# A change to a kernel

A Trainium2 kernel in Tile. Each change is traced through the code before it is run; then its result is given, and at the end why.

## The inputs

From the reference program:

~~~python
D_MODEL = 1024
BATCH = 1
SEQ = 256
DEPTH = 1
CHUNK = 64
HG_HEADS = 8
HG_DK = 64
HG_DV = 64
HG_WIDTH = HG_HEADS * HG_DK
CONV_WIDTH = 512
CONV_K = 3
N_BRANCH = 2
PEER_HEADS = 8
PEER_NKEYS = 128
PEER_N = PEER_NKEYS * PEER_NKEYS
PEER_QDIM = 256
PEER_HALF = PEER_QDIM // 2
PEER_TOPK = 16
PEER_BLOCK = 128
EPS = 1e-6
IN_SPLITS = [HG_WIDTH] * 4 + [CONV_WIDTH] * 3 + [N_BRANCH * D_MODEL]
IN_COLS = sum(IN_SPLITS)
DEPTH_2 = 2
HEAD_DIM = 64
SB_HEADS = 8
SB_WIDTH = SB_HEADS * HEAD_DIM
POOL_WINDOWS = (2, 4, 8, 16)
POOL_WIDTH = D_MODEL // 2
POOL_GROUP = POOL_WIDTH // len(POOL_WINDOWS)
EVEN_IN = 3 * SB_WIDTH + POOL_WIDTH
EVEN_MIX = SB_WIDTH + POOL_WIDTH
MOBA_HEADS = D_MODEL // HEAD_DIM
MOBA_WIDTH = MOBA_HEADS * HEAD_DIM
MOBA_BLOCK = 256
MOBA_TOPK = 3
MOBA_QCHUNK = 16
Q_BLOCK = 128
D_FF = 2816
N_EVEN = (DEPTH_2 + 1) // 2
N_ODD = DEPTH_2 // 2
RMS_EPS = 1e-6
_drawn_inputs = setup_inputs
def setup_inputs(seed=0):
    out = dict(first_inputs(seed))
    for name, value in second_inputs(seed + 1).items():
        if name != "x":
            out[name + "_2"] = value
    return out
def setup_inputs(seed=0):
    import zlib
    import numpy as np
    out = dict(_drawn_inputs(seed))
    spreads = {}
    factors = {'hg_lb_logits': 3.942, 'hg_out_norm_g': 3.575, 'norm_ffn_g': 2.842}
    for name, (base, spread) in spreads.items():
        noise = np.random.default_rng([zlib.crc32(name.encode()), seed]).standard_normal(out[name].shape)
        drawn = base * np.exp(spread * noise) if base else spread * noise
        out[name] = __import__('jax').numpy.asarray(drawn.astype(out[name].dtype))
    for name, factor in factors.items():
        out[name] = (out[name] * factor).astype(out[name].dtype)
    return out
~~~

## The kernel

This version passes the check below. Parts that the changes do not touch are left out, as marked.

~~~python
from contextlib import ExitStack
import numpy as np
import concourse.bacc as bacc
import concourse.bass as bass
import concourse.tile as tile
from concourse import mybir
from concourse.bass_utils import run_bass_kernel_spmd
F32 = mybir.dt.float32
F32R = mybir.dt.float32r
I32 = mybir.dt.int32
U32 = mybir.dt.uint32
U8 = mybir.dt.uint8
AF = mybir.ActivationFunctionType
ALU = mybir.AluOpType
AX = mybir.AxisListType
PSUM = bass.MemoryType.PSUM
DRAM = bass.MemoryType.DRAM
P = 128
D = 1024
T = 256
KD = D // P
EPS = 1e-6
CB = 8
LEVELS = (1, 2, 4, 8, 16, 32)
NKEYS = 128
PH = 8
TOPK = 16
FF = 22
NBLOCKS = 5220
NCHUNK = -(-NBLOCKS // CB)
GAINS = ("norm_mix_g", "norm_ffn_g", "norm_ffn1_2_0", "norm_mix_2_0", "norm_ffn2_2_0",
         "norm_ffn1_2_1", "norm_mix_2_1", "norm_ffn2_2_1", "norm_final_2", "norm_final_g")
VCOLS = {n: i * KD for i, n in enumerate(GAINS)}
_c = len(GAINS) * KD
for _n, _w in (("lb", 8), ("hg_g", 4), ("conv", 12), ("pscale", 4)):
    VCOLS[_n] = _c
    _c += _w
NV = _c
class Net:
    def __init__(self, tc, A, out):
        self.tc, self.nc, self.A, self.out = tc, tc.nc, A, out
        self.order = []
        self.raws, self.splits = {}, {}
        self.c = -1
        self.hooks = []
        self.sides = []
        self.norm_pending = False
        self.nz = 0
        self.sums = {}
        self.ssum1 = None
    RA, SA = 4, 2
    def load_chunk(self, i):
        if i in self.raws or i >= NCHUNK:
            return
        t = self.rawp.tile([P, CB * P], F32, name="raw")
        self.nc.sync.dma_start(t, self.A["w"][i])
        self.raws[i] = t
    def split_chunk(self, i):
        if i in self.splits or i >= NCHUNK:
            return
        self.load_chunk(i)
        raw = self.raws[i]
        hi = self.splitp.tile([P, CB * P], F32R, name="whi")
        lo = self.splitp.tile([P, CB * P], F32R, name="wlo")
        self.nc.scalar.copy(hi, raw)
        self.nc.vector.tensor_tensor(lo, raw, hi, op=ALU.subtract)
        self.splits[i] = (hi, lo)
        self.splits.pop(i - 8, None)
    def boundary(self, c):
        self.c = c
        for i in range(c, c + self.SA + 1):
            self.split_chunk(i)
        for i in range(c + self.SA, c + self.SA + self.RA):
            self.load_chunk(i)
        if self.nz < 64 and c >= 4:
            self.zero_fill()
        self.run_hooks(c)
        for s in list(self.sides):
            s[2] += s[1]
            while s[2] > 0:
                cost = next(s[0], "end")
                if cost == "end":
                    self.sides.remove(s)
                    break
                s[2] -= 1 if cost is None else cost
    def run_hooks(self, c):
        while self.hooks and self.hooks[0][0] <= c:
            self.hooks.pop(0)[1]()
    def hook(self, c, fn):
        self.hooks.append((c, fn))
    def side(self, g, n=1):
        self.sides.append([g, n, 0])
    def drain_sides(self):
        for s in self.sides:
            for _ in s[0]:
                pass
        self.sides = []
    def blk(self, name, k, m, n=1):
        i = len(self.order)
        if n > 1:
            assert i % n == 0
        c, o = divmod(i, CB)
        if o == 0:
            self.boundary(c)
        for j in range(n):
            self.order.append((name, k, m + j))
        hi, lo = self.splits[c]
        return hi[:, o * P:(o + n) * P], lo[:, o * P:(o + n) * P]
    def mm3(self, out, name, k, m, xh, xl, start, stop):
        wh, wl = self.blk(name, k, m)
        mm = self.nc.tensor.matmul
        mm(out, wh, xh, start=start, stop=False, skip_group_check=True)
        mm(out, wh, xl, start=False, stop=False, skip_group_check=True)
        mm(out, wl, xh, start=False, stop=stop, skip_group_check=True)
    def pair(self, specs, xh=None, xl=None, nk=KD, pool=None):
        xh = self.xh if xh is None else xh
        xl = self.xl if xl is None else xl
        ps = (pool or self.acc).tile([P, 2, T], F32, name="acc" if pool is None else "sm")
        for k in range(nk):
            for i, (name, m) in enumerate(specs):
                self.mm3(ps[:, i, :], name, k, m, xh[:, k, :], xl[:, k, :],
                         k == 0 and i == 0, k == nk - 1)
        return ps
    def tokmajor(self, name, m):
        mm = self.nc.tensor.matmul
        pss = [self.acc.tile([P, 512], F32, name="acc") for _ in range(2)]
        for k in range(KD):
            wh, wl = self.blk(name, k, m, 4)
            for t in range(2):
                xh = self.xh[:, k, t * P:(t + 1) * P]
                xl = self.xl[:, k, t * P:(t + 1) * P]
                mm(pss[t], xh, wh, start=(k == 0), stop=False)
                mm(pss[t], xh, wl, start=False, stop=False)
                mm(pss[t], xl, wh, start=False, stop=(k == KD - 1))
        return pss
    def units(self, us):
        for mm, ev in us:
            ps = mm()
            if self.norm_pending:
                self.norm_pending = False
                self.norm_stat()
                def fin(ps=ps, ev=ev):
                    self.norm_bcast()
                    ev(ps)
                self.hook(self.c + 2, fin)
            else:
                ev(ps)
    def pairs(self, specs, ev):
        return [((lambda s=s: self.pair(s)), (lambda ps, i=i: ev(i, ps))) for i, s in enumerate(specs)]
    def norm_k(self, k, gcol):
        nc = self.nc
        g = self.vec[:, gcol + k:gcol + k + 1]
        xk = self.x[:, k, :]
        nc.scalar.activation(self.xh[:, k, :], xk, AF.Copy, scale=g)
        nc.vector.scalar_tensor_tensor(self.xl[:, k, :], xk, g, self.xh[:, k, :],
                                       op0=ALU.mult, op1=ALU.subtract)
        self.ssum = self.stat_k(k, "ssum", nc.gpsimd)
        self.norm_pending = True
    def stat_k(self, k, name, eng):
        nc = self.nc
        if k == 0:
            self.sums[name] = self.sqp.tile([P, T], F32, name=name, bufs=1)
            nc.scalar.activation(self.sums[name], self.x[:, k, :], AF.Square)
        else:
            sq = self.sqp.tile([P, T], F32, name="sq")
            nc.scalar.activation(sq, self.x[:, k, :], AF.Square)
            eng.tensor_tensor(self.sums[name], self.sums[name], sq, op=ALU.add)
        return self.sums[name]
    def mid_k(self, k):
        self.ssum1 = self.stat_k(k, "ssum1", self.nc.vector)
        g = VCOLS["norm_final_g"] + k
        self.nc.vector.tensor_scalar(self.x[:, k, :], self.x[:, k, :], self.vec[:, g:g + 1], None,
                                     op0=ALU.mult)
    def rsqrt(self, v, w, scale, mul=None):
        nc = self.nc
        s = self.small.tile([P, 4, 16], F32, name="rs")
        a, y, z, r = (s[:, i, :w] for i in range(4))
        nc.vector.tensor_scalar(a, v, scale, EPS if mul is None else 0.0, op0=ALU.mult, op1=ALU.add)
# ... lines 179 to 188 left out
    def norm_stat(self):
        nc = self.nc
        ps = self.sm.tile([P, 512], F32, name="sm")
# ... lines 192 to 205 left out
    def bcast(self, ps, c):
        for t in range(2):
            self.nc.tensor.matmul(ps[:, t * P:(t + 1) * P], c[:, t:t + 1].to_broadcast([P, P]),
                                  self.ident, start=True, stop=True, skip_group_check=True)
    def norm_bcast(self):
        nc = self.nc
        ps = self.sm.tile([P, 2, T], F32, name="sm")
# ... lines 213 to 215 left out
        self.R = self.sqp.tile([P, T], F32, name="R", bufs=1)
        nc.vector.tensor_copy(self.R, ps[:, 0, :])
        self.R2 = self.R[:, None, :].to_broadcast([P, 2, T])
        if self.Rc1 is not None:
            r1 = self.sqp.tile([P, T], F32, name="ssum1", bufs=1)
            nc.vector.tensor_copy(r1, ps[:, 1, :])
            for k in range(KD):
                nc.gpsimd.tensor_tensor(self.x[:, k, :], self.x[:, k, :], r1, op=ALU.mult)
    def mulR(self, out, ps):
        self.nc.vector.tensor_tensor(out, ps, self.R2, op=ALU.mult)
    def split(self, hi, lo, src):
        self.nc.scalar.copy(hi, src)
        self.nc.vector.tensor_tensor(lo, src, hi, op=ALU.subtract)
    def open_acc(self):
        self.accs = [self.acc.tile([P, 2, T], F32, name="acc") for _ in range(4)]
    def acc_mm(self, name, k, m, sl, start, stop):
        self.mm3(self.accs[m // 2][:, m % 2, :], name, k, m, sl[0], sl[1],
                 start and m % 2 == 0, stop)
    def finish(self, i, alpha, gcol):
        s = slice(2 * i, 2 * i + 2)
        self.nc.vector.scalar_tensor_tensor(self.x[:, s, :], self.accs[i], alpha, self.x[:, s, :],
                                            op0=ALU.mult, op1=ALU.add)
        for m in (2 * i, 2 * i + 1):
            if gcol is None:
                self.ssum = self.stat_k(m, "ssum", self.nc.gpsimd)
            else:
                if gcol == VCOLS["norm_ffn1_2_0"]:
                    self.mid_k(m)
                self.norm_k(m, gcol)
    def out_tail(self, name, ks, sl, first, alpha, gcol):
        for i in range(KD // 2):
            for j, k in enumerate(ks):
                for m in (2 * i, 2 * i + 1):
                    self.acc_mm(name, k, m, sl(k), first and j == 0, j == len(ks) - 1)
            self.finish(i, alpha, gcol)
    def run(self, first=0, last=99):
        nc, tc = self.nc, self.tc
        pool = tc.tile_pool
        with pool(name="base", bufs=1) as base, pool(name="sqp", bufs=2) as self.sqp, \
# ... lines 255 to 260 left out
            A = self.A
            self.x = base.tile([P, KD, T], F32, name="x")
            self.xh = base.tile([P, KD, T], F32R, name="xh")
            self.xl = base.tile([P, KD, T], F32R, name="xl")
            self.vec = base.tile([P, NV], F32, name="vec")
            self.ident = base.tile([P, P], F32, name="ident")
            self.ones = base.tile([P, 1], F32, name="ones")
            self.mhalf = base.tile([P, 16], F32, name="mhalf")
            self.zero = base.tile([P, 256], F32, name="zero")
            self.G = dram.tile([NKEYS * NKEYS * T, 1], F32, name="G")
            nc.gpsimd.dma_start(self.vec, A["vec"])
            for k in range(KD):
                nc.scalar.dma_start(self.x[:, k, :], A["x"][k * P:(k + 1) * P, :])
            nc.gpsimd.dma_start(self.ident, A["ident"])
# ... lines 275 to 277 left out
            for i in range(self.RA):
                self.load_chunk(i)
            g0 = VCOLS[GAINS[first]]
            for k in range(KD):
                self.norm_k(k, g0)
            stages = [
                lambda g: self.mixer1(g), lambda g: self.peer(g),
                lambda g: self.ffn("a0", g), lambda g: self.even(g), lambda g: self.ffn("b0", g),
                lambda g: self.ffn("a1", g), lambda g: self.odd(g), lambda g: self.ffn("b1", g)]
            for i, st in enumerate(stages):
                if i > last:
                    break
                if i < first:
                    continue
                nxt = None if i == len(stages) - 1 else VCOLS[GAINS[i + 1]]
                st(nxt)
            if last < 90:
                self.norm_stat()
                self.norm_bcast()
                for k in range(KD):
                    nc.sync.dma_start(self.out[k * P:(k + 1) * P, :], self.x[:, k, :])
                return
            self.norm_stat()
            self.norm_bcast()
            for k in range(KD):
                g = self.vec[:, VCOLS["norm_final_2"] + k:VCOLS["norm_final_2"] + k + 1]
                nc.vector.scalar_tensor_tensor(self.x[:, k, :], self.x[:, k, :], g, self.R,
                                               op0=ALU.mult, op1=ALU.mult)
                nc.sync.dma_start(self.out[k * P:(k + 1) * P, :], self.x[:, k, :])
    def zero_fill(self):
        n = NKEYS * NKEYS * T // 64
        g = self.G.rearrange("(a p r c) o -> a p r (c o)", a=64, p=P, c=256)
        r = n // (P * 256)
        self.nc.sync.dma_start(g[self.nz], self.zero[:, None, :].to_broadcast([P, r, 256]))
        self.nz += 1
    def ffn(self, tag, gcol):
        nc = self.nc
        with self.tc.tile_pool(name="ffn" + tag, bufs=2) as wp, \
                self.tc.tile_pool(name="ffa" + tag, bufs=7) as ap:
            ah = {}
            def ev(f, ps):
                gu = wp.tile([P, 2, T], F32, name="gu")
                self.mulR(gu, ps)
                s = wp.tile([P, T], F32, name="s")
                nc.scalar.activation(s, gu[:, 0, :], AF.Silu)
                nc.vector.tensor_tensor(s, s, gu[:, 1, :], op=ALU.mult)
                hi, lo = ap.tile([P, T], F32R, name="ah"), ap.tile([P, T], F32R, name="al")
                self.split(hi, lo, s)
                ah[f] = (hi, lo)
            def down(k):
                for m in range(KD):
                    self.acc_mm("down" + tag, k, m, ah[k], k == 0, False)
            tail = 4
            nxt = 0
            self.open_acc()
            for f in range(FF):
                self.units([((lambda: self.pair([("gate" + tag, f), ("up" + tag, f)], pool=self.sm)),
                             (lambda ps, f=f: ev(f, ps)))])
                if f >= 1 and f < FF - 2 and nxt < FF - tail:
                    down(nxt)
                    nxt += 1
            while nxt < FF - tail:
                down(nxt)
                nxt += 1
            self.out_tail("down" + tag, range(FF - tail, FF), lambda k: ah[k], False, 0.5, gcol)
    def mixer1(self, gcol):
        nc = self.nc
        V = nc.vector
        with self.tc.tile_pool(name="m1", bufs=1) as p1, self.tc.tile_pool(name="m1t", bufs=2) as tp:
            ctx = ExitStack()
            ph = ctx.enter_context(self.tc.tile_pool(name="m1h", bufs=1))
            qp = ctx.enter_context(self.tc.tile_pool(name="m1q", bufs=2))
            big = lambda n, d=F32, f=4, p=p1: p.tile([P, f, T], d, name=n)
            pr, su, kk, qq = (big(n, p=ph) for n in ("pr", "su", "kk", "qq"))
            v = p1.tile([P, 2, 512], F32, name="v")
            gates = big("gates", F32, 16)
            hg, cbt = big("hg"), big("cb")
            u = p1.tile([P, 4, T + 2], F32, name="u")
            masks = p1.tile([P, len(LEVELS), P], U8, name="masks")
            maskf = ph.tile([P, len(LEVELS), P], F32, name="maskf")
# ... lines 358 to 361 left out
            def vt(n):
                return tp.tile([P, 2, T], F32, name=n)
            def ev_f(i, ps):
                t = vt("t")
                self.mulR(t, ps)
                nc.scalar.activation(t, t, AF.Sigmoid)
                for j in range(2):
                    c = 2 * i + j
                    V.tensor_scalar(pr[:, c, :], t[:, j, :], lbt[:, 1, c:c + 1], lbt[:, 0, c:c + 1],
                                    op0=ALU.mult, op1=ALU.add)
                s = slice(2 * i, 2 * i + 2)
                V.tensor_scalar(kk[:, s, :], pr[:, s, :], -1.0, 1.0, op0=ALU.mult, op1=ALU.add)
                V.tensor_scalar(pr[:, s, :], pr[:, s, :], 2.0 ** -63, None, op0=ALU.max)
            def ev_q(i, ps):
                t = vt("t")
                self.mulR(t, ps)
                nc.scalar.activation(qq[:, 2 * i:2 * i + 2, :], t, AF.Silu)
            def ev_v(ps):
                for t in range(2):
                    nc.scalar.activation(v[:, t, :], ps[t], AF.Copy, scale=self.Rc[:, t:t + 1])
            def ev_u(i, ps):
                t = vt("t")
                self.mulR(t, ps)
                V.tensor_tensor(u[:, i, 2:], t[:, 0, :], t[:, 1, :], op=ALU.mult)
            def ev_cb(i, ps):
                self.mulR(cbt[:, 2 * i:2 * i + 2, :], ps)
            def ev_hg(i, ps):
                t = hg[:, 2 * i:2 * i + 2, :]
                self.mulR(t, ps)
                nc.scalar.activation(t, t, AF.Silu)
            def ev_gate(i, ps):
                t = gates[:, 2 * i:2 * i + 2, :]
                self.mulR(t, ps)
                nc.scalar.activation(t, t, AF.Sigmoid)
            two = lambda b, n: [(("w_in", b + 2 * i), ("w_in", b + 2 * i + 1)) for i in range(n)]
            self.units(self.pairs(two(4, 2), ev_f) + self.pairs(two(0, 2), ev_q)
                       + [((lambda: self.tokmajor("w_in", 8)), ev_v)])
            oT, rows = big("oT"), {}
            self.side(self.hgrn(p1, ph, qp, pr, su, kk, qq, v, masks, oT, rows), 2)
            self.units(self.pairs([(("w_in", 20 + i), ("w_in", 24 + i)) for i in range(4)], ev_u)
                       + self.pairs(two(16, 2), ev_cb))
            ybh, ybl = big("ybh", F32R), big("ybl", F32R)
            cw = VCOLS["conv"]
            def conv():
                for i in range(4):
                    y = tp.tile([P, T], F32, name="y")
                    w = lambda k: self.vec[:, cw + k * 4 + i:cw + k * 4 + i + 1]
                    V.tensor_scalar(y, u[:, i, 0:T], w(0), None, op0=ALU.mult)
                    V.scalar_tensor_tensor(y, u[:, i, 1:T + 1], w(1), y, op0=ALU.mult, op1=ALU.add)
                    yield
                    V.scalar_tensor_tensor(y, u[:, i, 2:T + 2], w(2), y, op0=ALU.mult, op1=ALU.add)
                    V.tensor_tensor(y, y, cbt[:, i, :], op=ALU.mult)
                    self.split(ybh[:, i, :], ybl[:, i, :], y)
                    yield
            self.side(conv())
            self.units(self.pairs(two(12, 2), ev_hg) + self.pairs(two(28, 8), ev_gate))
            def ev_b(i, ps):
                V.tensor_tensor(gates[:, 8 + 2 * i:10 + 2 * i, :], gates[:, 8 + 2 * i:10 + 2 * i, :], ps,
                                op=ALU.mult)
# ... lines 421 to 424 left out
            ph = ctx.enter_context(self.tc.tile_pool(name="m1o", bufs=1))
            yah, yal = big("yah", F32R, p=ph), big("yal", F32R, p=ph)
            for i in range(4):
                y = tp.tile([P, T], F32, name="y")
                g = self.vec[:, VCOLS["hg_g"] + i:VCOLS["hg_g"] + i + 1]
                V.scalar_tensor_tensor(y, oT[:, i, :], g, hg[:, i, :], op0=ALU.mult, op1=ALU.mult)
                V.tensor_tensor(y, y, rows[i // 2][:, i % 2, :], op=ALU.mult)
                self.split(yah[:, i, :], yal[:, i, :], y)
            mh, ml = big("mh", F32R, 8, ph), big("ml", F32R, 8, ph)
            for i in range(4):
# ... lines 435 to 439 left out
                nc.gpsimd.tensor_tensor(t, t, gates[:, 8 + 2 * i:10 + 2 * i, :], op=ALU.add)
                self.split(mh[:, s, :], ml[:, s, :], t)
            sl = lambda k: (mh[:, k, :], ml[:, k, :])
            self.open_acc()
            for k in range(4):
                for m in range(KD):
                    self.acc_mm("w_out", k, m, sl(k), k == 0, False)
            self.out_tail("w_out", range(4, 8), sl, False, 1.0, gcol)
            ctx.close()
    def lower_bound(self, pool):
        nc, V = self.nc, self.nc.vector
        c = VCOLS["lb"]
        l0, l1 = self.vec[:, c:c + 4], self.vec[:, c + 4:c + 8]
        lb = pool.tile([P, 4, 4], F32, name="lbt")
        e = pool.tile([P, 2, 4], F32, name="lbe")
# ... lines 455 to 463 left out
    def hgrn(self, p1, ph, qp, pr, su, kk, qq, v, masks, oT, rows):
        nc = self.nc
        V, S, G, mm = nc.vector, nc.scalar, nc.gpsimd, nc.tensor.matmul
        cols = 4 * T
        flat = lambda t: t.rearrange("p a t -> p (a t)")
        def half(t, c, which):
            return flat(t).rearrange("p (n two c) -> p n two c", two=2, c=c)[:, :, which, :]
        levels = list(LEVELS) + [64, 128]
        E = ph.tile([P, len(levels), 4, T], F32, name="E")
# ... lines 473 to 490 left out
        sa = ph.tile([P, 8, T], F32, name="sa")
        sb = ph.tile([P, 8, P], F32, name="sb")
        def dst(t, par):
            return sa[:, par::2, 0:P] if t == 0 else sb[:, par::2, :]
        def rows_of(x, h):
            return x[(h % 2) * 64:(h % 2) * 64 + 64, h // 2, :]
        def two_banks(shape):
            return [self.sm.tile(shape, F32, name="sm") for _ in range(2)]
# ... lines 499 to 508 left out
        def make(li):
            c = levels[li]
            qk = qp.tile([P, 4, T], F32, name="qk")
            V.tensor_tensor(half(qk, c, 1), half(E[:, li], c, 1), half(qq, c, 1), op=ALU.mult)
            G.tensor_tensor(half(qk, c, 0), half(E[:, li], c, 0), half(kk, c, 0), op=ALU.mult)
            qks[li] = qk
        make(0)
        yield
        for li, c in enumerate(levels):
            qk = qks.pop(li)
            if li + 1 < len(levels):
                make(li + 1)
                yield
            if c <= 32:
# ... lines 523 to 551 left out
        ssq = ph.tile([P, 4, T], F32, name="ssq")
        for i in range(4):
            ps = self.sm.tile([P, 512], F32, name="sm")
# ... lines 555 to 563 left out
        ps = self.sm.tile([P, 512], F32, name="sm")
# ... lines 565 to 570 left out
        rx = ph.tile([P, 16, 64], F32, name="rx")
# ... lines 572 to 574 left out
        for i in range(4):
            if i % 2 == 0:
                ps = self.sm.tile([P, 2, T], F32, name="sm")
                rows[i // 2] = p1.tile([P, 2, T], F32, name=f"hr{i // 2}")
# ... lines 579 to 585 left out
    def headsel(self, pool):
        if not hasattr(self, "_hs"):
            self._hs = pool.tile([P, 2], F32, name="hsel")
            V = self.nc.vector
            V.memset(self._hs, 0.0)
            V.memset(self._hs[0:64, 0:1], 1.0)
            V.memset(self._hs[64:128, 1:2], 1.0)
        return self._hs
    def peer(self, gcol):
        nc = self.nc
        V, S, mm = nc.vector, nc.scalar, nc.tensor.matmul
        with self.tc.tile_pool(name="pe", bufs=1) as p1, self.tc.tile_pool(name="pew", bufs=2) as wp:
            acts = p1.tile([P, NKEYS, T], F32, name="acts")
            tail = acts.rearrange("p j t -> p (j t)")
            self.top = NKEYS * T
            def carve(n, dt=F32):
                self.top -= n
                a = tail[:, self.top:self.top + n]
                return a if dt == F32 else a.bitcast(dt)
            sc = carve(PH * 4 * NKEYS).rearrange("p (h t s n) -> p h t s n", h=PH, t=2, s=2)
            keys = carve(PH * 2 * NKEYS).rearrange("p (h s n) -> p h s n", h=PH, s=2)
            nc.gpsimd.dma_start(keys, self.A["keys"])
            qv = [carve(2 * T).rearrange("p (s t) -> p s t", s=2) for _ in range(3)]
            while self.nz < 64:
                self.zero_fill()
            def ev(h, ps):
                q = qv[h % 3]
                self.mulR(q, ps)
                def score():
                    p2 = self.sm.tile([P, 2, 2, NKEYS], F32, name="sm")
                    for t in range(2):
                        for s in range(2):
                            mm(p2[:, t, s, :], q[:, s, t * P:(t + 1) * P], keys[:, h, s, :], start=True,
                               stop=True, skip_group_check=True)
                    S.copy(sc[:, h], p2)
                self.hook(self.c + 2, score)
                if h == 0:
                    self.hook(self.c + 2, lambda: self.side(self.topk(carve, sc), 5))
            self.units(self.pairs([(("wq", 2 * h), ("wq", 2 * h + 1)) for h in range(PH)], ev))
            for j in range(NKEYS):
                if j % 2 == 0:
                    ps = self.acc.tile([P, 2, T], F32, name="acc")
                for k in range(KD):
                    self.mm3(ps[:, j % 2, :], "U", k, j, self.xh[:, k, :], self.xl[:, k, :],
                             k == 0 and j % 2 == 0, k == KD - 1)
                if j == NKEYS - 24:
                    self.drain_sides()
                if j % 2 == 1:
                    a = acts[:, j - 1:j + 1, :]
                    self.mulR(a, ps)
                    S.activation(a, a, AF.Gelu)
            gv = self.G.rearrange("(j p t) o -> p j (t o)", p=P, t=T)
            bufs = [z[:, 4 * i:4 * i + 4, :].bitcast(F32) for z in (self.xh, self.xl) for i in range(2)]
            gt, ws = {}, {}
            def gload(q):
                if q < NKEYS // 4 and q not in gt:
                    nc.gpsimd.dma_start(bufs[q % 4], gv[:, 4 * q:4 * q + 4, :])
                    gt[q] = bufs[q % 4]
            def make(j):
                if j >= NKEYS or j in ws:
                    return
                for q in range(j // 4, j // 4 + 3):
                    gload(q)
                w = wp.tile([P, T], F32, name="w")
                V.tensor_tensor(w, acts[:, j, :], gt[j // 4][:, j % 4, :], op=ALU.mult)
                hi, lo = wp.tile([P, T], F32R, name="wh", bufs=3), wp.tile([P, T], F32R, name="wl", bufs=3)
                self.split(hi, lo, w)
                ws[j] = (hi, lo)
            self.open_acc()
            tl = 2
            for j in range(NKEYS - tl):
                make(j)
                make(j + 1)
                for m in range(KD):
                    self.acc_mm("V", j, m, ws[j], j == 0, False)
            for j in range(NKEYS - tl, NKEYS):
                make(j)
            self.out_tail("V", range(NKEYS - tl, NKEYS), lambda k: ws[k], False, 1.0, gcol)
    def topk(self, carve, sc):
        nc, tc = self.nc, self.tc
        V, S = nc.vector, nc.scalar
        iot = carve(16)
        tok = carve(2)
        nc.gpsimd.dma_start(iot, self.A["iota"])
        nc.gpsimd.dma_start(tok, self.A["tok"])
        adr = carve(PH * 2 * TOPK, I32).rearrange("p (h t k) -> p h t k", h=PH, t=2)
        gat = carve(PH * 2 * TOPK).rearrange("p (h t k) -> p h t k", h=PH, t=2)
        NB = 2
        val = [carve(64).rearrange("p (t s k) -> p t s k", t=2, s=2) for _ in range(NB)]
        idx = [carve(64, U32).rearrange("p (t s k) -> p t s k", t=2, s=2) for _ in range(NB)]
        idf = [carve(64).rearrange("p (t s k) -> p t s k", t=2, s=2) for _ in range(NB)]
        s2 = carve(4 * NKEYS).rearrange("p (t s n) -> p t s n", t=2, s=2)
        cand = [carve(512).rearrange("p (t n) -> p t n", t=2) for _ in range(NB)]
        cand2 = carve(512).rearrange("p (t n) -> p t n", t=2)
        ts = [carve(32).rearrange("p (t k) -> p t k", t=2) for _ in range(NB)]
        pos = [carve(32, U32).rearrange("p (t k) -> p t k", t=2) for _ in range(NB)]
        ab = carve(64, U32).rearrange("p (t s k) -> p t s k", t=2, s=2)
        abf = carve(64).rearrange("p (t s k) -> p t s k", t=2, s=2)
        oh = carve(1024).rearrange("p (x k n) -> p x k n", x=4, k=TOPK)
        sel = carve(64).rearrange("p (t s k) -> p t s k", t=2, s=2)
        sm_ = carve(8)
        af = carve(32).rearrange("p (t k) -> p t k", t=2)
        prev = []
        for h in range(PH):
            b = h % NB
            for t in range(2):
                for s in range(2):
                    src, tmp = sc[:, h, t, s, :], s2[:, t, s, :]
                    vv, ii = val[b][:, t, s, :], idx[b][:, t, s, :]
                    V.max(vv[:, 0:8], src)
                    V.max_index(ii[:, 0:8], vv[:, 0:8], src)
                    yield
                    V.match_replace(out=tmp, in_to_replace=vv[:, 0:8], in_values=src, imm_value=-3e38)
                    V.max(vv[:, 8:16], tmp)
                    V.max_index(ii[:, 8:16], vv[:, 8:16], tmp)
                    yield
            V.tensor_copy(idf[b], idx[b])
            for t in range(2):
                c3 = cand[b][:, t, :].rearrange("p (a c) -> p a c", a=TOPK)
                V.tensor_tensor(c3, val[b][:, t, 0, :, None].to_broadcast([P, TOPK, TOPK]),
                                val[b][:, t, 1, None, :].to_broadcast([P, TOPK, TOPK]), op=ALU.add)
                vv, ii = ts[b][:, t, :], pos[b][:, t, :]
                V.max(vv[:, 0:8], cand[b][:, t, :])
                yield
                V.max_index(ii[:, 0:8], vv[:, 0:8], cand[b][:, t, :])
                V.match_replace(out=cand2[:, t, :], in_to_replace=vv[:, 0:8], in_values=cand[b][:, t, :],
                                imm_value=-3e38)
                yield
                V.max(vv[:, 8:16], cand2[:, t, :])
                V.max_index(ii[:, 8:16], vv[:, 8:16], cand2[:, t, :])
                yield
            V.tensor_scalar(ab[:, :, 0, :], pos[b], 4, None, op0=ALU.logical_shift_right)
            V.tensor_scalar(ab[:, :, 1, :], pos[b], 15, None, op0=ALU.bitwise_and)
            V.tensor_copy(abf, ab)
            ohx = oh
            V.tensor_tensor(ohx, abf.rearrange("p t s k -> p (t s) k")[:, :, :, None]
                            .to_broadcast([P, 4, TOPK, TOPK]),
                            iot[:, None, None, :].to_broadcast([P, 4, TOPK, TOPK]), op=ALU.is_equal)
            yield
            V.tensor_tensor(ohx, ohx, idf[b].rearrange("p t s k -> p (t s) k")[:, :, None, :]
                            .to_broadcast([P, 4, TOPK, TOPK]), op=ALU.mult)
            yield
            V.reduce_sum(sel.rearrange("p t s k -> p (t s) k"), ohx, axis=AX.X)
            yield
            V.tensor_scalar(af, sel[:, :, 0, :], float(NKEYS), None, op0=ALU.mult)
            V.tensor_tensor(af, af, sel[:, :, 1, :], op=ALU.add)
            for t in range(2):
                V.tensor_scalar(adr[:, h, t, :], af[:, t, :], float(T), tok[:, t:t + 1], op0=ALU.mult,
                                op1=ALU.add)
                V.tensor_scalar(sm_[:, t:t + 1], ts[b][:, t, 0:1], -1.0, None, op0=ALU.mult)
                S.activation(gat[:, h, t, :], ts[b][:, t, :], AF.Exp, bias=sm_[:, t:t + 1],
                             accum_out=sm_[:, 2 + t:3 + t])
            yield
            V.reciprocal(sm_[:, 4:6], sm_[:, 2:4])
            for t in range(2):
                V.tensor_scalar(gat[:, h, t, :], gat[:, h, t, :], sm_[:, 4 + t:5 + t], None, op0=ALU.mult)
            cur = []
            for t in range(2):
                for k in range(TOPK):
                    d = nc.gpsimd.indirect_dma_start(
                        out=self.G, out_offset=bass.IndirectOffsetOnAxis(ap=adr[:, h, t, k:k + 1], axis=0),
                        in_=gat[:, h, t, k:k + 1], in_offset=None, compute_op=ALU.add)
                    for e in cur:
                        tc.declare_no_dep(d.ins, e.ins, reason="distinct experts of one head, or tokens")
                    cur.append(d)
                    if k % 8 == 7:
                        yield
    def even(self, gcol):
        nc = self.nc
        V, S, G, mm = nc.vector, nc.scalar, nc.gpsimd, nc.tensor.matmul
        with self.tc.tile_pool(name="ev", bufs=1) as p1, self.tc.tile_pool(name="evt", bufs=2) as tp:
            big = lambda n, d=F32, f=4: p1.tile([P, f, T], d, name=n)
            v = p1.tile([P, 2, 512], F32, name="v")
            qk = [p1.tile([P, 2, T], F32, name=f"qk{i}") for i in range(4)]
            tri = p1.tile([P, 2, P], F32, name="tri")
            nc.gpsimd.dma_start(tri, self.A["tri"])
            inv = big("inv")
            nc.gpsimd.dma_start(inv, self.A["inv"])
            u = p1.tile([P, 4, T + 16], F32, name="u")
            w1, w2 = p1.tile([P, T + 16], F32, name="w1"), p1.tile([P, T + 16], F32, name="w2")
# ... lines 766 to 772 left out
            def ev_v(ps):
                for t in range(2):
                    S.activation(v[:, t, :], ps[t], AF.Copy, scale=self.Rc[:, t:t + 1])
            def ev_qk(i, ps):
                V.scalar_tensor_tensor(qk[i][:, 0, :], ps[:, 0, :], 0.125, self.R, op0=ALU.mult,
                                       op1=ALU.mult)
                V.tensor_tensor(qk[i][:, 1, :], ps[:, 1, :], self.R, op=ALU.mult)
                self.side(attn(i))
            def causal(x):
                G.affine_select(x, x, pattern=[[1, P]], compare_op=ALU.is_gt, fill=0.0, base=0,
                                channel_multiplier=-1)
            def attn(i):
                zs, ws = [], []
                yield
                for j in range(2):
                    q, k = qk[i][j * 64:j * 64 + 64, 0, :], qk[i][j * 64:j * 64 + 64, 1, :]
                    z = self.sm.tile([P, 512], F32, name="sm")
# ... lines 790 to 792 left out
                    w = tp.tile([P, 384], F32, name="sp", bufs=4)
# ... lines 794 to 813 left out
                o = self.sm.tile([P, 512], F32, name="sm")
                for j in range(2):
# ... lines 816 to 818 left out
                    mm(r[:, P:T], v[:, 1, vs], w[:, T:T + P], start=False, stop=True, skip_group_check=True)
                self.split(oh[:, i, :], ol[:, i, :], o[:, 0:T])
                yield
            def ev_u(i, ps):
                for j in range(2):
# ... lines 824 to 831 left out
                    t = tp.tile([P, T], F32, name="pt")
                    V.tensor_tensor(t, src[:, 16:], inv[:, g, :], op=ALU.mult)
                    V.tensor_tensor(t, t, u[:, g, 16:], op=ALU.subtract)
                    self.split(plh[:, g, :], pll[:, g, :], t)
            nc.scalar.preload_act_table_set("natural_log_exp_and_others")
            two = lambda b, n: [(("ew_in", b + 2 * i), ("ew_in", b + 2 * i + 1)) for i in range(n)]
            self.units([((lambda: self.tokmajor("ew_in", 8)), ev_v)]
                       + self.pairs(two(12, 2), ev_u)
                       + self.pairs([(("ew_in", i), ("ew_in", 4 + i)) for i in range(4)], ev_qk))
            for i in range(2):
                ps = self.acc.tile([P, 2, T], F32, name="acc")
# ... lines 843 to 845 left out
                for j in range(2):
                    g = 2 * i + j
                    t = tp.tile([P, T], F32, name="pt")
                    V.tensor_scalar(t, ps[:, j, :], self.vec[:, VCOLS["pscale"] + g:VCOLS["pscale"] + g + 1],
                                    None, op0=ALU.mult)
                    self.split(mph[:, g, :], mpl[:, g, :], t)
            self.open_acc()
            def sl(k):
                return (mph[:, k - 4, :], mpl[:, k - 4, :]) if k >= 4 else (oh[:, k, :], ol[:, k, :])
            for k in range(4, 8):
                for m in range(KD):
                    self.acc_mm("ew_out", k, m, sl(k), k == 4, False)
            self.drain_sides()
            self.out_tail("ew_out", range(4), sl, False, 1.0, gcol)
    def odd(self, gcol):
        nc = self.nc
        V, S, G, mm = nc.vector, nc.scalar, nc.gpsimd, nc.tensor.matmul
        with self.tc.tile_pool(name="od", bufs=1) as p1, self.tc.tile_pool(name="odt", bufs=2) as tp:
            v = [p1.tile([P, 2, 512], F32, name=f"v{i}") for i in range(2)]
            qk = [p1.tile([P, 2, T], F32, name=f"qk{i}") for i in range(8)]
            dist = p1.tile([P, 384], F32, name="dist")
            nc.gpsimd.dma_start(dist, self.A["dist"])
            oh, ol = (p1.tile([P, 8, T], F32R, name=n) for n in ("oh", "ol"))
            def ev_v(i):
                def f(ps):
                    for t in range(2):
                        S.activation(v[i][:, t, :], ps[t], AF.Copy, scale=self.Rc[:, t:t + 1])
                return f
            def ev_qk(i, ps):
                self.mulR(qk[i], ps)
                self.side(attn(i))
            def attn(i):
                yield
                ws = []
                for j in range(2):
                    h = 2 * i + j
                    q, k = qk[i][j * 64:j * 64 + 64, 0, :], qk[i][j * 64:j * 64 + 64, 1, :]
                    z = self.sm.tile([P, 512], F32, name="sm")
                    mm(z[:, 0:P], q[:, 0:P], k[:, 0:P], start=True, stop=True, skip_group_check=True)
                    mm(z[:, P:P + T], q[:, P:T], k, start=True, stop=True, skip_group_check=True)
                    w = tp.tile([P, 384], F32, name="sp", bufs=4)
                    st = tp.tile([P, 8], F32, name="st", bufs=4)
# ... lines 888 to 902 left out
                for j in range(2):
                    w = ws[j]
                    z = self.sm.tile([P, 512], F32, name="sm")
# ... lines 906 to 910 left out
                o = self.sm.tile([P, 512], F32, name="sm")
                for j in range(2):
# ... lines 913 to 916 left out
                    mm(r[:, P:T], vv[:, 1, vs], w[:, T:T + P], start=False, stop=True, skip_group_check=True)
                self.split(oh[:, i, :], ol[:, i, :], o[:, 0:T])
                yield
            self.units([((lambda i=i: self.tokmajor("qkv", 16 + 4 * i)), ev_v(i)) for i in range(2)]
                       + self.pairs([(("qkv", i), ("qkv", 8 + i)) for i in range(8)], ev_qk))
            sl = lambda k: (oh[:, k, :], ol[:, k, :])
            self.open_acc()
            for k in range(4):
                for m in range(KD):
                    self.acc_mm("w_o", k, m, sl(k), k == 0, False)
            self.drain_sides()
            self.out_tail("w_o", range(4, 8), sl, False, 1.0, gcol)
def sources(i):
    def mat(w):
        return lambda k, m: w[k * P:(k + 1) * P, m * P:(m + 1) * P]
    s = {"w_in": mat(i["w_in"][0]), "w_branch_hg": mat(i["w_branch_hg"][0]),
         "w_branch_conv": mat(i["w_branch_conv"][0]), "w_out": mat(i["w_out"][0]),
# ... lines 934 to 936 left out
    u = i["peer_u"][0]
    s["U"] = lambda k, j: u[j * P:(j + 1) * P, k * P:(k + 1) * P].T
    wp = i["even_w_pool_2"][0]
    s["w_pool"] = lambda k, g: wp[g]
    for t, f in (("a", "ffn1"), ("b", "ffn2")):
        for l in range(2):
# ... lines 943 to 945 left out
def weights_of(i, order):
    src = sources({n: np.asarray(a) for n, a in i.items()})
    w = np.zeros((NCHUNK, P, CB, P), np.float32)
    for n, (name, k, m) in enumerate(order):
        w[n // CB, :, n % CB, :] = src[name](k, m)
    return w.reshape(NCHUNK, P, CB * P)
def arrays_of(i):
    i = {n: np.asarray(a) for n, a in i.items()}
    A = {"x": np.ascontiguousarray(i["x"][0].T)}
    cols = lambda v: np.ascontiguousarray(v.reshape(-1, P).T)
    g = {"norm_mix_g": i["norm_mix_g"][0], "norm_ffn_g": i["norm_ffn_g"][0], "norm_final_g": i["norm_final_g"], "norm_final_2": i["norm_final_2"]}
    for n in ("norm_ffn1_2", "norm_mix_2", "norm_ffn2_2"):
        for l in range(2):
            g[f"{n}_{l}"] = i[n][l]
    vec = np.concatenate([cols(g[n]) for n in GAINS]
                         + [cols(i["hg_lb_logits"][0]), cols(i["hg_lb_logits"][1]), cols(i["hg_out_norm_g"][0])]
                         + [cols(i["conv_w"][0][k]) for k in range(3)]
                         + [cols(i["even_pool_scale_2"][0])], axis=1)
    A["vec"] = np.ascontiguousarray(vec)
    keys = np.stack([i["peer_keys1"][0], i["peer_keys2"][0]], axis=1)
    A["keys"] = np.ascontiguousarray(keys.transpose(3, 0, 1, 2))
# ... lines 967 to 979 left out
def kernel(**inputs):
    arrays = arrays_of(inputs)
    nc = bacc.Bacc("TRN2", target_bir_lowering=False, num_devices=1)
    A = {n: nc.dram_tensor("in_" + n, a.shape, mybir.dt.from_np(a.dtype), kind="ExternalInput").ap()
         for n, a in arrays.items()}
    A["w"] = nc.dram_tensor("in_w", (NCHUNK, P, CB * P), F32, kind="ExternalInput").ap()
    out = nc.dram_tensor("out_0_dram", (D, T), F32, kind="ExternalOutput").ap()
    E = mybir.EngineType
# ... lines 988 to 995 left out
~~~

## The check

Each version is built for the chip and then run in the instruction-level simulator with its race detector on. The run must end, and the outputs must be finite and agree with the reference within bounds. A version can fail by a data race, a semaphore race, a deadlock, NaN or inf, wrong values, a read of memory that it has not written, or a refusal by the build. The simulator fills memory that was never written with NaN and refuses most reads of bytes that still belong to an earlier tile. Tile gives a tile its slot at its first write; tiles of one tag take their slots in the order in which the code first writes them, while other ready work may be reordered; a deadlock over slots is found when the kernel is built. The race detector takes semaphore waits and drains, with what follows from them, as order. Queue order serves between TensorE's matmuls and transposes, except in the row-tile case below; on another engine it does not order a compute instruction's write after an earlier compute instruction's read, whatever the distance. It also counts as data races, when nothing orders them, two engines on one PSUM bank and 32-partition quadrant, reads included; two matmuls from different row tiles of one tiling mode into one bank and quadrant; and two Pool instructions in which different Q7 cores both read or both write the same 16 partitions, the cores being counted from each operand's start partition. A wait on an engine's compute instruction covers its earlier compute instructions. Most reads of SBUF or PSUM bytes last written under another tensor's name are refused, padding included.

## Change 1, to the kernel above

~~~diff
--- before.py
+++ after.py
@@ -25,6 +25,7 @@
 NKEYS = 128
 PH = 8
 TOPK = 16
+TK = 1.2
 FF = 22
 NBLOCKS = 5220
 NCHUNK = -(-NBLOCKS // CB)
@@ -47,6 +48,7 @@
         self.norm_pending = False
         self.nz = 0
         self.sums = {}
+        self.pre = None
         self.ssum1 = None
     RA, SA = 4, 2
     def load_chunk(self, i):
@@ -68,6 +70,8 @@
         self.splits.pop(i - 8, None)
     def boundary(self, c):
         self.c = c
+        if self.pre:
+            self.pre()
         for i in range(c, c + self.SA + 1):
             self.split_chunk(i)
         for i in range(c + self.SA, c + self.SA + self.RA):
@@ -606,6 +610,13 @@
             keys = carve(PH * 2 * NKEYS).rearrange("p (h s n) -> p h s n", h=PH, s=2)
             nc.gpsimd.dma_start(keys, self.A["keys"])
             qv = [carve(2 * T).rearrange("p (s t) -> p s t", s=2) for _ in range(3)]
+            xn = carve(KD * T).rearrange("p (k t) -> p k t", k=KD)
+            def normed():
+                for k in range(KD):
+                    g = VCOLS["norm_ffn_g"] + k
+                    V.scalar_tensor_tensor(xn[:, k, :], self.x[:, k, :], self.vec[:, g:g + 1], self.R,
+                                           op0=ALU.mult, op1=ALU.mult)
+                    yield 0.33
             while self.nz < 64:
                 self.zero_fill()
             def ev(h, ps):
@@ -620,8 +631,11 @@
                     S.copy(sc[:, h], p2)
                 self.hook(self.c + 2, score)
                 if h == 0:
-                    self.hook(self.c + 2, lambda: self.side(self.topk(carve, sc), 5))
+                    self.side(normed(), 0.6)
+                    self.hook(self.c + 2, lambda: self.side(self.topk(carve, sc), TK))
             self.units(self.pairs([(("wq", 2 * h), ("wq", 2 * h + 1)) for h in range(PH)], ev))
+            for k in range(KD):
+                self.split(self.xh[:, k, :], self.xl[:, k, :], xn[:, k, :])
             for j in range(NKEYS):
                 if j % 2 == 0:
                     ps = self.acc.tile([P, 2, T], F32, name="acc")
@@ -631,9 +645,7 @@
                 if j == NKEYS - 24:
                     self.drain_sides()
                 if j % 2 == 1:
-                    a = acts[:, j - 1:j + 1, :]
-                    self.mulR(a, ps)
-                    S.activation(a, a, AF.Gelu)
+                    S.activation(acts[:, j - 1:j + 1, :], ps, AF.Gelu)
             gv = self.G.rearrange("(j p t) o -> p j (t o)", p=P, t=T)
             bufs = [z[:, 4 * i:4 * i + 4, :].bitcast(F32) for z in (self.xh, self.xl) for i in range(2)]
             gt, ws = {}, {}
@@ -651,15 +663,16 @@
                 hi, lo = wp.tile([P, T], F32R, name="wh", bufs=3), wp.tile([P, T], F32R, name="wl", bufs=3)
                 self.split(hi, lo, w)
                 ws[j] = (hi, lo)
+            make(0)
+            nxt = iter(range(1, NKEYS))
+            self.pre = lambda: make(next(nxt, NKEYS))
             self.open_acc()
             tl = 2
             for j in range(NKEYS - tl):
-                make(j)
-                make(j + 1)
                 for m in range(KD):
                     self.acc_mm("V", j, m, ws[j], j == 0, False)
-            for j in range(NKEYS - tl, NKEYS):
-                make(j)
+            self.pre = None
+            make(NKEYS - 1)
             self.out_tail("V", range(NKEYS - tl, NKEYS), lambda k: ws[k], False, 1.0, gcol)
     def topk(self, carve, sc):
         nc, tc = self.nc, self.tc
@@ -694,11 +707,11 @@
                     vv, ii = val[b][:, t, s, :], idx[b][:, t, s, :]
                     V.max(vv[:, 0:8], src)
                     V.max_index(ii[:, 0:8], vv[:, 0:8], src)
-                    yield
+                    yield 0.42
                     V.match_replace(out=tmp, in_to_replace=vv[:, 0:8], in_values=src, imm_value=-3e38)
                     V.max(vv[:, 8:16], tmp)
                     V.max_index(ii[:, 8:16], vv[:, 8:16], tmp)
-                    yield
+                    yield 0.63
             V.tensor_copy(idf[b], idx[b])
             for t in range(2):
                 c3 = cand[b][:, t, :].rearrange("p (a c) -> p a c", a=TOPK)
@@ -706,14 +719,14 @@
                                 val[b][:, t, 1, None, :].to_broadcast([P, TOPK, TOPK]), op=ALU.add)
                 vv, ii = ts[b][:, t, :], pos[b][:, t, :]
                 V.max(vv[:, 0:8], cand[b][:, t, :])
-                yield
+                yield 1.0
                 V.max_index(ii[:, 0:8], vv[:, 0:8], cand[b][:, t, :])
                 V.match_replace(out=cand2[:, t, :], in_to_replace=vv[:, 0:8], in_values=cand[b][:, t, :],
                                 imm_value=-3e38)
-                yield
+                yield 0.67
                 V.max(vv[:, 8:16], cand2[:, t, :])
                 V.max_index(ii[:, 8:16], vv[:, 8:16], cand2[:, t, :])
-                yield
+                yield 0.7
             V.tensor_scalar(ab[:, :, 0, :], pos[b], 4, None, op0=ALU.logical_shift_right)
             V.tensor_scalar(ab[:, :, 1, :], pos[b], 15, None, op0=ALU.bitwise_and)
             V.tensor_copy(abf, ab)
@@ -721,12 +734,12 @@
             V.tensor_tensor(ohx, abf.rearrange("p t s k -> p (t s) k")[:, :, :, None]
                             .to_broadcast([P, 4, TOPK, TOPK]),
                             iot[:, None, None, :].to_broadcast([P, 4, TOPK, TOPK]), op=ALU.is_equal)
-            yield
+            yield 1.5
             V.tensor_tensor(ohx, ohx, idf[b].rearrange("p t s k -> p (t s) k")[:, :, None, :]
                             .to_broadcast([P, 4, TOPK, TOPK]), op=ALU.mult)
-            yield
+            yield 1.13
             V.reduce_sum(sel.rearrange("p t s k -> p (t s) k"), ohx, axis=AX.X)
-            yield
+            yield 1.13
             V.tensor_scalar(af, sel[:, :, 0, :], float(NKEYS), None, op0=ALU.mult)
             V.tensor_tensor(af, af, sel[:, :, 1, :], op=ALU.add)
             for t in range(2):
@@ -735,7 +748,7 @@
                 V.tensor_scalar(sm_[:, t:t + 1], ts[b][:, t, 0:1], -1.0, None, op0=ALU.mult)
                 S.activation(gat[:, h, t, :], ts[b][:, t, :], AF.Exp, bias=sm_[:, t:t + 1],
                              accum_out=sm_[:, 2 + t:3 + t])
-            yield
+            yield 1.0
             V.reciprocal(sm_[:, 4:6], sm_[:, 2:4])
             for t in range(2):
                 V.tensor_scalar(gat[:, h, t, :], gat[:, h, t, :], sm_[:, 4 + t:5 + t], None, op0=ALU.mult)
@@ -749,7 +762,7 @@
                         tc.declare_no_dep(d.ins, e.ins, reason="distinct experts of one head, or tokens")
                     cur.append(d)
                     if k % 8 == 7:
-                        yield
+                        yield 0.15
     def even(self, gcol):
         nc = self.nc
         V, S, G, mm = nc.vector, nc.scalar, nc.gpsimd, nc.tensor.matmul
~~~

### Trace

1. The diff, in order.
 - `TK = 1.2` and `self.pre = None`: names only.
 - `boundary`: calls `self.pre()` before the splits of that chunk.
 - `peer`: `xn = carve(KD * T)` takes 2048 more columns from the end of `acts`. The generator `normed` writes them on VectorE, costing 0.33 per step.
 - `ev(0)`: adds side `normed` at rate 0.6; side `topk` goes from rate 5 to rate 1.2.
 - After the `wq` units: eight `self.split` calls rewrite `self.xh`/`self.xl` from `xn`.
 - U loop: GELU reads PSUM `ps` directly, and `mulR` goes.
 - V loop: `make` moves to `self.pre`, one call per chunk.
 - `topk`: each `yield` now gives a cost.

2. Chunk positions. `mixer1` uses `w_in` 44×8 = 352 blocks, two branch matrices of 32, and `w_out` 64: 480 blocks, 60 chunks. As a check, wq 128, U 1024, V 1024, four ffn of 528, even 196 and odd 256 bring the sum to 5220, which equals `NBLOCKS`. So wq is chunks 60 to 75, U is 76 to 203 with one chunk per `j` (chunk 76+j), and V is 204 to 331.

3. Is `xn` complete before the split reads it? The first wq pair ends with `self.c` = 61. `norm_pending` is set, so `fin` is hooked at 63; it runs `norm_bcast`, then `ev(0)`, which adds `normed`. The sides loop of boundary 63 already serves it. The eighth write follows cumulative cost 2.31, and 0.6×4 = 2.4 passes that at boundary 66. The split comes after chunk 75. `self.R` is written in `norm_bcast` before `normed` begins, and `x` is not changed by the wq or U code. The operands are legal: SBUF tensors on VectorE, with a `[P, 1]` scalar from `vec`. No unwritten read here.

4. Is the new `xh`/`xl` safe against the wq matmuls still reading the old one? Both are Tile tiles, so the write waits for those readers. U then multiplies x·g·R, which replaces the removed `mulR`. The GELU reads the whole `ps` pair after its last matmul, a tracked dependency. ScalarE may read PSUM.

5. V loop. `make(0)` runs before chunk 204. Boundary 204 calls make(1), a middle boundary 204+60 calls make(61), and boundary 329 (j = 125) calls make(126). Then `self.pre = None` and make(127) follow. Each `ws[j]` exists before the chunk of its use. With three `wh` slots, make(j+1) displaces j−2, whose matmuls were issued in iteration j−2. That closes the slot question.

6. Layout of the carved scratch, in fp32 columns of `acts` (32768 in all). After sc 4096, keys 2048, qv 1536 and xn 2048, `top` is 23040. `topk` is a generator, so its carving happens at its first `next`, below `xn`: iot 23024, tok 23022, adr 22766, gat 22510, val down to 22382, idx 22254, idf 22126, s2 21614, cand 20590, cand2 20078, ts 20014, pos 19950, ab 19886, abf 19822, oh 18798, sel 18734, sm_ 18726, af 18694. Row j of `acts` is columns 256j to 256j+255. Row 73 starts at 18688, so `af`, `sm_`, `sel` and the start of `oh` lie in row 73, and `oh` reaches row 77.

7. Does `topk` end before the U loop writes row 73? Old version: 22 yields per head, 176 in all, at 5 per boundary is about 36 boundaries, ending near j = 24; its scratch began at column 20742, in row 81. The old code had ample distance.

8. New version. Cost per head: 4×(0.42+0.63) = 4.2; 2×(1.0+0.67+0.7) = 4.74; 1.5+1.13+1.13 = 3.76; 1.0; 4×0.15 = 0.6. Total 14.3, or 114.4 for eight heads. The side is added by the hook at chunk 65, so boundary c has granted 1.2×(c−64). The end needs 96 grants: chunk 160, which is j = 84.

9. Is there a line that drains earlier? `if j == NKEYS - 24: self.drain_sides()` acts at j = 104, too late. At j = 73 (chunk 149, 85 grants, 102.0) head 7, which begins at 100.1, is still in its first top-16 searches. The code then issues `S.activation(acts[:, j - 1:j + 1, :], ps, AF.Gelu)` for rows 72 and 73, over `af`, `sm_` and `sel`.

10. What follows. Head 7 writes `ohx` after cumulative 100.1+8.94 = 109.04, at 91 grants, j = 79. By then rows 73 to 77 hold finished activations, and the one-hot and index products land on them. `sel` follows, and `af` near cumulative 112.8, about j = 82 or 83. `af` holds expert numbers up to 16383, in tokens 6 to 37 of row 73. No later line rewrites those rows; `make(73)` multiplies them by G and feeds them to the V matmuls.

11. The reverse damage is also present. `pos[1]` for t = 0 (columns 19950 to 19965) is completed at 89 grants, the boundary of j = 77; the GELU of rows 76 and 77 then overwrites it before the shift at j = 79 reads it. `ts[1]` (20014 on) lies in row 78, overwritten at the end of j = 79 and read by the Exp later. Head 7 thus gets wrong experts and gates. Addresses stay within G, since a failed one-hot match only gives 0.

12. Could another class come first? All these accesses name one tile, `acts`, so Tile orders them in code order: there is no race on SBUF, no stale-tile refusal and no unwritten read. The overwriting values are finite. One possibility remains in DRAM: wrong `pos` can make two indices of head 7 equal, while `declare_no_dep` drops the order among those accumulates. Whether the detector sees that depends on runtime addresses and is uncertain; the Trainium skill's DMA page does say that an accumulate beside an unordered one to the same bytes can lose an addition.

13. Weighing. The slower `topk` surely outlives the moment when U reaches its scratch, 10 or so iterations too long. Corrupted activations on about five rows, some of them in the thousands, are certain on every schedule. The DRAM race is only possible. The forecast is finite but wrong outputs.

Verdict before the run: it gives wrong values (chance of passing: 4 in 100).

### Result

The version failed with a data race.

~~~text
RaceCondition: Single-core race (core 0)
READ(G_88) without proper synchronization with prior op WRITE(G_88) that updates DMASW6_49 to 464, but this READ only waited on DMASW6_49 >= 448. Both are SDMA packets (numbered per (queue, engine) ring, over the whole run, in the order their producers registered them): prior is packet #230 on SWDGE queue 0 (qPoolDynamic) engine 0; current is packet #231 on SWDGE queue 0 (qPoolDynamic) engine 0: same ring (engine 0), but no packet from #230 up to (not including) #231 carries DMB, and a bit on the later packet itself orders nothing before it. Remedy: DMB on the earlier packet (or one between th [cut]
Prior Instruction I-6821 :  PL DMACopy wait:S[DVE_49]>=742 out=[dt.float32@G_88_set:[[1, 4194304], [1, 1]]] in=[dt.float32@acts_2573_set+22734:[[32768, 128], [1, 1]], dt.int32@acts_2573_set+22990:[[32768, 128], [1, 1]], R[Pool_last_index_6819]] queue=qPoolDynamic mode=Copy oob_is_err=True cce_op=AluOpType.add single_packet=False ant_dge_precooked=False  update:S[DMASW6_49]+=16
Current Instruction I-6824 :  PL DMACopy wait:S[DMASW7_49]>=448 out=[dt.float32@G_88_set:[[1, 4194304], [1, 1]]] in=[dt.float32@acts_2573_set+22735:[[32768, 128], [1, 1]], dt.int32@acts_2573_set+22991:[[32768, 128], [1, 1]], R[Pool_last_index_6822]] queue=qPoolDynamic mode=Copy oob_is_err=True cce_op=AluOpType.add single_packet=False ant_dge_precooked=False  update:S[DMASW7_49]+=16
~~~

## Trying a fix

Steps 11 and 12 found this fault. Offsets 22734 and 22735 are gat[7, 0, 0] and gat[7, 0, 1], with addresses at 22990 and 22991: head 7's corrupted indices coincide, between accumulates that declare_no_dep leaves unordered. topk must end before row 73's GELU.

~~~diff
--- before.py
+++ after.py
@@ -26,5 +26,5 @@
 PH = 8
 TOPK = 16
-TK = 1.2
+TK = 1.4
 FF = 22
 NBLOCKS = 5220
@@ -643,5 +643,5 @@
                     self.mm3(ps[:, j % 2, :], "U", k, j, self.xh[:, k, :], self.xl[:, k, :],
                              k == 0 and j % 2 == 0, k == KD - 1)
-                if j == NKEYS - 24:
+                if j == NKEYS - 56:
                     self.drain_sides()
                 if j % 2 == 1:
~~~

At 1.4 per boundary, 82 grants give 114.8 against the 114.4 needed, so topk ends at chunk 146, j = 70. Columns below 18432 are all that the GELU has written then, and scratch begins at 18694. The drain at j = 72 now guards the same limit. The scores still precede their heads. No new storage or slot appears; what remains is a fault in the V loop or the direct GELU that the race hid, which seems unlikely. Chance of passing: 88 in 100.

The patched version passed the check.

The run confirms both lines together, neither alone (not run on a chip). The patch cures the overlap: `topk` ends before its scratch is overwritten. It gives up part of the slower pacing, 1.4 against 1.2 per boundary. By the counts `topk` has already ended when the drain at j = 72 is reached, so the rate does the work; that drain with the rate left at 1.2 would, by the same counts, also end `topk` in time (not run). The forecast's "Columns below 18432 are all that the GELU has written then" is wrong: at the boundary of j = 70 it is columns below 17920.

## Why change 1 failed

Scratch carved from a growing result is safe only while its last use, read or write, precedes the write of the row that holds it. `tc.declare_no_dep` holds only while the experts that one head picks for one token are distinct. The Trainium skill's DMA page gives the chip's side: an unordered accumulate on the same bytes can lose an addition, so a chip is harmed, besides the corrupted activations. Before the change, rate 5 ended `topk` near j = 24, and scratch began in row 81.

The trace in hindsight. Steps 6 to 11 found the overwrite; their column, chunk and grant counts hold on recount. The weak point is step 12, carried into 13: "Whether the detector sees that depends on runtime addresses and is uncertain", then "The DRAM race is only possible". Step 11 already had both halves: `pos[1]` for t = 0 replaced by activation bits, and a failed match giving 0. Those bits shifted right by 4 almost never match `iot`, so the first index is nearly always 0, and only the low four bits choose among 16 second indices. Two given k agree in about 1 token of 16, and there are 128 tokens, so a collision was all but certain. The forecast also missed the order of the check: the detector stops at the DMA during the run, while wrong values are seen only at the outputs. The wrong values that step 13 predicted were therefore never reached. The patched version has neither: `topk` ends at j = 70, before the GELU of rows 72 and 73.

To carry over. When background work is slowed whose scratch shares a tile with a growing result, compare its last step with the row that overwrites the scratch. If the corrupted bytes feed indices under a `declare_no_dep` on distinctness, compute whether indices now collide, since that race is reported before any output comparison.
